# A change to a kernel

A Trainium2 kernel in raw Bass. Each change is traced through the code before it is run; then its result is given, and at the end why.

## The inputs

From the reference program:

~~~python
D_MODEL = 1024
BATCH = 1
SEQ = 256
DEPTH = 1
D_MIX = 2 * D_MODEL
ML_HEADS = 4
ML_DV = D_MODEL // ML_HEADS
ML_DQK = ML_DV // 2
ML_QK = ML_HEADS * ML_DQK
ML_WIDTH = ML_HEADS * ML_DV
SSM_WIDTH = D_MIX - ML_WIDTH
SSM_HEADDIM = 64
SSM_HEADS = SSM_WIDTH // SSM_HEADDIM
SSM_GROUPS = 4
SSM_STATE = 128
SSM_CONV_DIM = SSM_WIDTH + 2 * SSM_GROUPS * SSM_STATE
CONV_K = 5
CHUNK = 128
N_EXPERTS = 64
TOP_K = 8
N_EXPERT_GROUPS = 8
TOPK_GROUPS = 4
D_EXPERT = D_MODEL // 4
ROUTED_SCALE = 2.5
MOE_BLOCK = 512
LN_EPS = 1e-5
RMS_EPS = 1e-5
ALPHA = (2 * DEPTH) ** 0.25
BETA = (8 * DEPTH) ** -0.25
IN_SIZES = (ML_QK, ML_QK, ML_WIDTH, ML_WIDTH, 2 * ML_HEADS, 2 * ML_HEADS, SSM_WIDTH, SSM_CONV_DIM, 2 * SSM_HEADS)
IN_SCALES = (D_MODEL ** -0.5,) * 8 + (0.1 * D_MODEL ** -0.5,)
IN_SPLITS = tuple(int(s) for s in np.cumsum(IN_SIZES)[:-1])
D_IN_PROJ = sum(IN_SIZES)
kernel_name = 'hymba_mlstm_mamba2_moe_encoder_block'
~~~

The reference program's inputs, by name, type and shape:

~~~text
x: float32 [1, 256, 1024]
w_in: float32 [1, 1024, 6192]
ml_i_bias: float32 [1, 8]
ml_f_bias: float32 [1, 8]
ml_norm_w: float32 [1, 1024]
conv_w: float32 [1, 5, 2048]
conv_b: float32 [1, 2048]
dt_bias: float32 [1, 32]
a_log: float32 [1, 32]
d_skip: float32 [1, 16]
ssm_norm_w: float32 [1, 1024]
w_out: float32 [1, 2048, 1024]
ln1_g: float32 [1, 1024]
ln1_b: float32 [1, 1024]
w_router: float32 [1, 1024, 64]
router_bias: float32 [1, 64]
w_exp_gate: float32 [1, 64, 1024, 256]
w_exp_up: float32 [1, 64, 1024, 256]
w_exp_down: float32 [1, 64, 256, 1024]
w_sh_gate: float32 [1, 1024, 256]
w_sh_up: float32 [1, 1024, 256]
w_sh_down: float32 [1, 256, 1024]
ln2_g: float32 [1, 1024]
ln2_b: float32 [1, 1024]
~~~

## The kernel

This version passes the check below. Parts that the changes do not touch are left out, as marked.

~~~python
from contextlib import ExitStack
import concourse.bass as bass
from concourse import mybir
F32 = mybir.dt.float32
F32R = mybir.dt.float32r
BF16 = mybir.dt.bfloat16
I32 = mybir.dt.int32
ALU = mybir.AluOpType
ACT = mybir.ActivationFunctionType
AX_X = mybir.AxisListType.X
P = 128
D = 1024
S = 256
T = S // P
KD = D // P
H = 4
DV = D // H
# ... lines 18 to 25 left out
E = 64
# ... lines 27 to 29 left out
FE = D // 4
# ... lines 31 to 33 left out
R = P // 2
# ... lines 35 to 40 left out
KIB = 256
O_RING = 0
O_XT = 72 * KIB
O_XPAD = 80 * KIB
O_XBC = O_XPAD + CT * (S + 4)
O_V = O_XBC + CT * S
O_QK = O_V + T * H * (DV + 1)
O_ST = O_QK + 8 * KIB
# ... lines 49 to 62 left out
UNIT = 8 * KIB
CUNITS = 12
# ... lines 65 to 73 left out
STATIC_B = STATIC // 2
PER = 3
RJ = 8
LOOP0 = 5
EXTRA = 2
NARROW = 68
NJ = 144
PARTS = 3
PLACES = 20
PAIRED_FROM = 6
WHOLE_FROM = 10
SHARED_B = 10
SQUARES_AFTER = 1
SPLIT_K = 10
# ... lines 88 to 93 stand in the diff
    with ctx:
        def sem(name):
            return ctx.enter_context(nc.semaphore(name))
        def small(name, shape, dt=F32):
# ... lines 98 to 103 left out
        def at(off, *dims, rows=P):
# ... lines 105 to 107 left out
            v = arena[0:rows, off:off + n]
            if len(dims) == 2:
                v = v.rearrange("p (a b) -> p a b", a=dims[0])
            elif len(dims) == 3:
                v = v.rearrange("p (a b c) -> p a b c", a=dims[0], b=dims[1])
            return v
        bank = [ctx.enter_context(nc.psum_tensor(f"bank{i}", [P, 512], F32)) for i in range(8)]
        xT = at(O_XT, KD, S)
        unit = [at(O_RING + i * UNIT, UNIT) for i in range(RING_U)]
        PLACE_AT = [*[O_RING + i * UNIT for i in range(12)], *[O_W + i * UNIT for i in range(8)]]
        place = [at(o, UNIT) for o in PLACE_AT]
        assert len(place) == PLACES and UNIT == KD * 256 == 2 * D
# ... lines 120 to 122 left out
        xdt = at(O_XPAD, 2, T, D)
        ln1 = at(O_XPAD, 2, D)
# ... lines 125 to 127 left out
        osig = at(O_Z, T, D)
# ... lines 129 to 134 left out
        rows = [at(o, 2, 4, S) for o in (O_RING + 64 * KIB, O_XBC)]
# ... lines 136 to 171 left out
        y_hi = rounded("y_hi", O_ST, D)
        y_lo = rounded("y_lo", O_ST + D, D)
# ... lines 174 to 184 left out
        onehotT = [rounded(f"onehotT{i}", O_QK + 896 + 2 * T * NJ + i * 256, T, P) for i in range(2)]
        h_part = [nc.alloc_sbuf_tensor_at(f"h_part{i}", [P, T, D], BF16,
# ... lines 187 to 193 left out
        phhT = at(o_mo + 2 * P + 2 * FE, 2, P)
# ... lines 195 to 205 left out
        zb = small("zb", [P, P], BF16)
# ... lines 207 to 216 left out
        stat = small("stat", [P, 8, 6])
        mv = small("mv", [P, 8, 2])
        vv = small("vv", [P, 5, 16])
# ... lines 220 to 223 left out
        before = small("before", [P, P], BF16)
# ... lines 225 to 238 left out
        s_late = sem("s_late")
        s_ln2 = sem("s_ln2")
        s_xin = sem("s_xin")
        s_out = sem("s_out")
# ... lines 243 to 249 stand in the diff
        jobs_ready = sem("jobs_ready")
        prefix_ready = sem("prefix_ready")
        prefix_read = sem("prefix_read")
        perm_ready = sem("perm_ready")
# ... lines 254 to 309 left out
        slotT_read = sem("slotT_read")
        gu_ready = sem("gu_ready")
        silu_done = sem("silu_done")
        hidden_ready = sem("hidden_ready")
# ... lines 314 to 324 stand in the diff
        CPAIR, VSTEP, OSTEP, ZSTEP = 1, 13, 17, 21
        ZROWS = ((ZSTEP, ZSTEP + 1), (ZSTEP + 2,), (ZSTEP + 3,), ())
        ZUNIT = ZSTEP - CPAIR
        M_COL, M_COL2, M_ST, M_CB, M_XS, M_Y, M_SQ, M_H = 0, 1, 2, 6, 10, 14, 18, 20
        MIXED = ((SPLIT_K // 2 + 1, SPLIT_K // 2 + 1), (SPLIT_K // 2 + 2, SPLIT_K // 2 + 3))
        assert MIXED[1][1] == OUNITS
        SRC = {(d, t): [b for b, (bd, _, bt, _) in enumerate(BLOCKS) if (bd, bt) == (d, t)]
               for d in range(2) for t in range(T)}
        FIRST_LOADS = STATIC + RJ * LOOP0 + EXTRA
        FIRST_B = STATIC_B + PER * LOOP0 + EXTRA // 2 + T
        TURN_LOADS = 2 * RJ
        TURN_B = 2 * PER
        assert FIRST_B % 2 == 1
# ... lines 338 to 347 left out
        assert len(BATCHES) == FIRST_B and len(TURN) == TURN_B
        def shared(b, turn):
            return b - SHARED_B if turn is None and SHARED_B <= b < SHARED_B + T else None
        def routed(b, turn):
            if turn is not None:
                return turn * TURN_B + (FIRST_B - T + b)
            return b - min(max(b - SHARED_B, 0), T)
        def column(b, turn):
            if turn is None and b < FIRST_B:
                return BATCHES[b][1]
            if turn is None:
                return TURN[b - FIRST_B][1]
# ... lines 360 to 365 stand in the diff
            return TURN[(b if turn is not None else b - FIRST_B) % TURN_B][2]
        def loads_of(b, turn):
            w = width(b, turn)
            if shared(b, turn):
                return []
            if closes(b, turn) or (turn is None and b < PAIRED_FROM):
                return [[(part, q)] for part in range(PARTS) for q in range(w)]
            if turn is not None or b < WHOLE_FROM:
                return [[(0, q), (1, q)] for q in range(w)] + [[(2, q)] for q in range(w)]
            return [[(part, q) for part in range(PARTS)] for q in range(w)]
# ... lines 376 to 378 left out
        for turn, batches in ((None, FIRST_B), (0, TURN_B)):
            if turn is not None:
                before_turns = [fills[:], signals[:]]
            for b in range(batches):
                order[turn is None, b] = []
                for whole in loads_of(b, turn):
                    for i, third in enumerate(whole):
                        at_c = c % PLACES
                        if i == 0 or PLACE_AT[at_c] != PLACE_AT[at_c - 1] + UNIT:
                            first = at_c
                            signals[first] += 1
                            order[turn is None, b].append([])
                        order[turn is None, b][-1].append(third)
                        spot[(turn is None, b) + third] = (at_c, fills[at_c], first, signals[first])
                        fills[at_c] += 1
                        c += 1
        for part in range(PARTS):
            spot[True, SHARED_B + 1, part, 0] = spot[True, SHARED_B, part, 0]
        turn_fills, turn_signals = [[n - m for n, m in zip(x, y)] for x, y in zip((fills, signals), before_turns)]
        def home(b, turn, part, q):
            return spot[turn is None, b, part, q][0]
        def uses(b, turn, part, q):
            i, n, _, _ = spot[turn is None, b, part, q]
            return n if turn is None else turn * turn_fills[i] + n
        def signal(b, turn, part, q):
            return full[spot[turn is None, b, part, q][2]]
        def landed(b, turn, part, q):
            _, _, i, n = spot[turn is None, b, part, q]
            return n * 16 if turn is None else (turn * turn_signals[i] + n) * 16
        LN2_AT, RESULT = c % PLACES, (c + 1) % PLACES
        ln2 = place[LN2_AT].rearrange("p (i n) -> p i n", i=2)
        ytmp = place[RESULT].rearrange("p (t n) -> p t n", t=T)
# ... lines 411 to 413 left out
        def _(sp):
            for i in range(FIRST):
                k = slice(i * KD // FIRST, (i + 1) * KD // FIRST)
                sp.dma_start(wgi[:, k], a["wgi"][:, k]).then_inc(s_gatew[i], 16)
            sp.dma_start(unit[0][:, 0:UNIT // 2], a["wc"][0][:, 0:UNIT // 2]).then_inc(s_first, 16)
            sp.dma_start(unit[0][:, UNIT // 2:], a["wc"][0][:, UNIT // 2:]).then_inc(unit_full[0], 16)
            for u in range(1, UNITS):
                if u == 2:
                    sp.dma_start(ident[:], a["ident"]).then_inc(s_ident, 16)
                if u == CONV_AT:
                    sp.dma_start(at(O_CW, CT * TAPS), a["convw"]).then_inc(s_conv, 16)
                    sp.dma_start(convb[:], a["convb"]).then_inc(s_conv, 16)
                if u >= RING_U:
                    sp.wait_ge(proj_ready, u - RING_U + 2)
                if u < CUNITS:
                    src = a["wc"][u]
                elif u < ZUNIT:
                    src = a["wn"][u - CUNITS]
                elif u < CUNITS + RUNITS:
                    src = a["wc"][CUNITS + u - ZUNIT]
                else:
                    c = (u - CUNITS - RUNITS) * UNIT
                    src = a["wo"][:, c:c + UNIT]
                sp.dma_start(unit[u % RING_U], src).then_inc(unit_full[u % RING_U], 16)
            number = [sp.alloc_register(f"number{q}") for q in range(4)]
            def third(e, part):
                src = a["we"][e] if isinstance(e, int) else a["we"][bass.ds(e, 1)].rearrange("o p n -> (o p) n")
                return src[:, part * UNIT:(part + 1) * UNIT]
            def load_first(c):
                b, part, q = c // 6, c % 6 // 2, c % 2
                i = home(b, None, part, q)
                sp.dma_start(place[i], third(2 * b + q, part)).then_inc(signal(b, None, part, q), 16)
            def load_batch(b, turn):
                w = width(b, turn)
                jobs = []
                for q in range(0 if shared(b, turn) is not None else w):
                    c = column(b, turn) + q
                    sp.reg_load(number[q], eid[0:1, c:c + 1] if turn is None else eid[0:1, bass.ds(c, 1)])
# ... lines 452 to 458 stand in the diff
                            sp.wait_ge(free[home(b, turn, p, q)], uses(b, turn, p, q))
                    src = a["ws"]
                    if shared(b, turn) is None:
                        src = a["we"][bass.ds(jobs[q], 1)].rearrange("o p n -> (o p) n")
                    sp.dma_start(at(PLACE_AT[home(b, turn, part, q)], n * UNIT),
# ... lines 464 to 479 stand in the diff
            sp.wait_ge(ssm_ready, 3)
            load_first(14)
            sp.wait_ge(ssm_ready, 4)
            load_first(13)
            sp.wait_ge(decay_exp, FAMS * NB)
            load_first(15)
            sp.wait_ge(y_ready, 1)
            load_first(16)
            for u in range(4):
                sp.wait_ge(mix_used, u + 1)
                load_first(u)
            load_first(12)
            sp.wait_ge(y_ssm, G)
            load_first(17)
            sp.wait_ge(mix_used, 5)
            load_first(4)
            sp.wait_ge(mix_used, OUNITS)
            for u in range(5, RING_U):
                load_first(u)
            sp.wait_ge(h_ready, 2 * T)
            load_first(10)
            sp.wait_ge(logit_ready, T)
            load_first(9)
            sp.wait_ge(misc_ready, M_H + 4)
            sp.wait_ge(h_rest0, 2 * T)
            sp.wait_ge(h_part2, 3)
            load_first(11)
            sp.wait_ge(table_ready, 1)
            for b in range(STATIC_B, FIRST_B):
                load_batch(b, None)
            n_turns = sp.value_load(rounds[0:1, 0:1], min_val=1, max_val=6)
            with sp.Fori(0, n_turns) as j:
                for b in range(TURN_B):
                    load_batch(b, j)
# ... lines 514 to 522 stand in the diff
            nc.gpsimd.memset(xpad[:, :, 0:2], 0.0).then_inc(pads_ready, 1)
            nc.gpsimd.memset(xpad[:, :, S + 2:S + 4], 0.0).then_inc(pads_ready, 1)
            nc.gpsimd.memset(zb[:], 0.0).then_inc(pads_ready, 1)
            nc.gpsimd.memset(onesb[:], 1.0).then_inc(pads_ready, 1)
# ... lines 527 to 531 left out
            pool.dma_start(nrm, a["nrm"].to_broadcast([P, D])).then_inc(s_vec, 16)
# ... lines 533 to 537 left out
            def decay_rows(fam):
                i = ROWS_AT[fam]
                r0 = ML0 if fam == 0 else 4 * (fam - 1)
                pool.dma_start(rows[i], rows_hbm[:, :, r0:r0 + 4, :].to_broadcast([P, 2, 4, S])
                               ).then_inc(rows_full[i], 16)
                pool.wait_ge(rows_full[i], 16 * ROWS_AT[:fam + 1].count(i))
                for d, t in ((0, 0), (0, 1), (1, 0), (1, 1)):
                    c = rows[i][:, d, :, t * P:(t + 1) * P]
# ... lines 546 to 555 left out
            pool.dma_start(at(O_ST, T * D), a["x"]).then_inc(s_xin, 16)
# ... lines 557 to 560 left out
            pool.dma_start(at(O_XPAD, 2 * D), a["ln"][:, 0:2 * D].to_broadcast([P, 2 * D])).then_inc(s_late, 16)
# ... lines 562 to 569 left out
            def rest(t, c, count):
                pool.wait_ge(h_part0, count)
                nc.gpsimd.tensor_tensor(h_rest[:, t, c], h[:, t, c], h_part[0][:, t, c], ALU.subtract
                                        ).then_inc(h_rest0, 1)
            def third_part(t, c, count):
                pool.wait_ge(h_part1, count)
                nc.gpsimd.tensor_tensor(h_part[2][:, t, c], h_rest[:, t, c], h_part[1][:, t, c], ALU.subtract
                                        ).then_inc(h_part2, 1)
            halves = [slice(0, 512), slice(512, D)]
# ... lines 579 to 587 left out
            def pool_link(ins):
                ins.then_inc(s_pool, 1)
# ... lines 590 to 602 left out
        def _(pe):
# ... lines 604 to 642 left out
            for n in range(CPAIR + 4, CPAIR + 8):
                project_unit(n)
                if n == CPAIR + 4:
                    pe.wait_ge(s_ident, 16)
                    pe.wait_ge(em_ready, 1)
                    ps = misc(M_COL)
# ... lines 649 to 653 left out
                    ps = misc(M_COL2)
# ... lines 655 to 660 left out
            for hd in range(H):
                ps = misc(M_ST + hd)
# ... lines 663 to 671 left out
            for g in range(G):
                ps = misc(M_CB + g)
# ... lines 674 to 678 left out
            for m in range(4):
                ps = misc(M_XS + m)
# ... lines 681 to 706 left out
            for g in range(G):
# ... lines 708 to 718 left out
                for c in range(2):
                    ps = bank[6 + g % 2][:, c * S:(c + 1) * S]
                    for d, s, first, last in ((0, 0, True, False), (0, 1, False, False),
                                              (1, 0, False, False), (1, 1, False, True)):
                        for i in range(2):
# ... lines 724 to 732 left out
                            mm = nc.tensor.matmul(to, xdt[:, d, s, col:col + HP], mv_w, start=first, stop=last,
                                                  skip_group_check=True)
                mm.then_inc(ssm_ready, 1)
            def y_transpose(m):
                if m == 0:
                    pe.wait_ge(y_ready, 1)
                ps = misc(M_Y + m)
# ... lines 740 to 764 left out
            for k in range(SPLIT_K):
# ... lines 766 to 769 left out
                if k == SQUARES_AFTER:
                    pe.wait_ge(ones_ready, 1)
                    pe.wait_ge(sq_sum, G)
                    for m in range(2):
                        ps = misc(M_SQ + m)
# ... lines 775 to 782 left out
            def transposes(t):
                for half in range(2):
                    pe.wait_ge(h_ready, 2 * t + half + 1)
                    ps = misc(M_H + 2 * t + half)
# ... lines 787 to 841 left out
            def job_tables():
                pe.wait_ge(perm_ready, 1)
                pe.wait_ge(tokT_read, 1)
# ... lines 845 to 851 left out
            def gate_tables():
                pe.wait_ge(tokT_read, 2)
# ... lines 854 to 857 left out
            def gather(v, half):
                for k in range(4 * half, 4 * half + 4):
                    for t in range(T):
                        for i in range(3):
                            mm = nc.tensor.matmul(bank[1 + half][:, (k % 4) * P:(k % 4 + 1) * P],
                                                  h_part[i][:, t, k * P:(k + 1) * P], onehotb[v][:, t, :],
                                                  start=(t == 0 and i == 0), stop=(t == T - 1 and i == 2))
                mm.then_inc(gather_ready, 1)
            def gather_all(t, half):
                for k in range(4 * half, 4 * half + 4):
                    for i in range(3):
                        mm = nc.tensor.matmul(bank[1 + half][:, (k % 4) * P:(k % 4 + 1) * P],
# ... lines 870 to 881 stand in the diff
            gather(0, 0)
            prefixes()
            gather(0, 1)
            token_tables()
            def batch(b, turn, v):
                p = b if turn is None else turn * TURN_B + (FIRST_B + b)
                n = routed(b, turn)
# ... lines 889 to 894 stand in the diff
                rows = [slice(q * m, (q + 1) * m) for q in range(w)]
                def gather_next():
                    t_next = shared(b + 1, turn)
# ... lines 898 to 900 left out
                    if first:
# ... lines 902 to 904 left out
                    for half in range(2):
                        if half == 1 and not first:
                            pe.wait_ge(ylo_ready, n * 2 - 1)
# ... lines 908 to 910 left out
                            gather_all(t_next, half)
                if not first:
                    gather_next()
# ... lines 914 to 922 stand in the diff
                        job_tables()
                    for q in range(w):
                        mm = nc.tensor.matmul(bank[0][rows[q], :], hc[v][:, k, rows[q]],
                                              place[at_q[part][q]][:, c:c + 512],
                                              start=(k == 0), stop=(k == KD - 1))
                        if k % 4 == 3 and t_all != 0:
                            mm.then_inc(free[at_q[part][q]], 1)
                    if k == 4 and t_all is None:
                        if not first:
# ... lines 932 to 939 left out
                        cols = slice(c, c + w) if turn is None else bass.ds(c, w)
# ... lines 941 to 944 left out
                if t_all == 0:
                    mm.then_inc(sh_gu, 1)
                if scatters:
                    pe.wait_ge(ylo_ready, n * 2)
# ... lines 949 to 955 stand in the diff
                    gather_next()
                    gate_tables()
                    pe.wait_ge(gathered, 3)
                if t_all is None:
                    pe.wait_ge(slotT_read, n + 1)
                else:
                    pe.wait_ge(gathered, p * 2 + 3)
                pe.wait_ge(hidden_ready, p + 1)
                for f in range(2):
# ... lines 965 to 1012 stand in the diff
                k = slice(i * KD // FIRST, (i + 1) * KD // FIRST)
                act.dma_start(xT[:, k], a["xT"][:, k]).then_inc(s_gatew[i], 16)
            act.dma_start(rc[:], a["rc"]).then_inc(s_rc, 16)
# ... lines 1016 to 1019 left out
            def evac(n, dst, src, scale=1.0, func=ACT.Copy):
                act.wait_ge(proj_ready, n + 1)
                nc.scalar.activation(dst, src, func, scale=scale).then_inc(proj_evac, 1)
# ... lines 1023 to 1028 left out
            def decay_exps(fam, first=0, end=NB):
                for b, (d, s, t, diag) in list(enumerate(BLOCKS))[first:end]:
# ... lines 1031 to 1036 left out
                    for j in range(4):
                        ps = bank[2 + n % 2][:, j * P:(j + 1) * P]
                        hd = SH + j if fam == 0 else 4 * (fam - 1) + j
                        row = rows[ROWS_AT[fam]][:, d, j, t * P:(t + 1) * P]
                        if diag and d != t:
                            row = masked[ROWS_AT[fam]][:, d, j, :]
                        ex = nc.scalar.activation(ps, row, ACT.Exp,
# ... lines 1044 to 1073 left out
            nc.scalar.activation(vv[:, 1, 0:8], vv[:, 0, 0:8], ACT.Sqrt).then_inc(sqrt_done, 1)
# ... lines 1075 to 1102 left out
            def roots(c, count):
                act.wait_ge(var_ready, count)
                nc.scalar.activation(vv[:, 1, c], vv[:, 0, c], ACT.Sqrt)
                nc.scalar.activation(vv[:, 2, c], vv[:, 0, c], ACT.Copy, scale=-0.5).then_inc(sqrt_done, 1)
# ... lines 1107 to 1111 left out
            def first_part_of(t, c, count):
                act.wait_ge(h_ready, count)
                nc.scalar.activation(h_part[0][:, t, c], h[:, t, c], ACT.Copy).then_inc(h_part0, 1)
            def second_part_of(t, c, count):
                act.wait_ge(h_rest0, count)
                nc.scalar.activation(h_part[1][:, t, c], h_rest[:, t, c], ACT.Copy).then_inc(h_part1, 1)
# ... lines 1118 to 1131 left out
            def gather_copy(n, v, half):
                act.wait_ge(gather_ready, n)
                nc.scalar.activation(hc[v][:, 4 * half:4 * half + 4, :],
                                     bank[1 + half][:, :].rearrange("p (k c) -> p k c", k=4), ACT.Copy
# ... lines 1136 to 1139 left out
            nc.scalar.activation(rkT[0:E, :], bank[3][0:E, 0:S], ACT.Copy).then_inc(tokT_read, 1)
            nc.scalar.activation(gateT, bank[3][0:E, S:2 * S], ACT.Copy).then_inc(tokT_read, 1)
            def expert_batch(b, turn, v):
                p = b if turn is None else turn * TURN_B + (FIRST_B + b)
                q = width(b, turn) - 1
                n = routed(b, turn)
                first = turn is None and b == 0
                if not first:
# ... lines 1148 to 1151 left out
                else:
                    act.wait_ge(free[home(b, turn, 1, q)], uses(b, turn, 1, q) + 1)
                if not first:
                    act.wait_ge(hidden_ready, p)
                nc.scalar.activation(psg, bank[0][:, 0:FE], ACT.Silu).then_inc(silu_done, 1)
                if first:
                    gather_copy(3, 1, 0)
                    gather_copy(4, 1, 1)
                    act.wait_ge(rank_table, 2)
                    nc.scalar.activation(gateJ, bank[5][:, 0:T * NJ].rearrange("p (t q) -> p t q", t=T), ACT.Copy
                                         ).then_inc(gate_table, 1)
                if shared(b, turn) is not None:
# ... lines 1164 to 1171 stand in the diff
            with act.Fori(0, n_turns) as j:
                for b in range(TURN_B):
                    expert_batch(b, j, (FIRST_B + b) % 2)
            roots(slice(0, T), 4)
        @block.vector
        def _(dve):
            V = nc.vector
            chain = [0]
            def link(ins):
                ins.then_inc(s_dve, 1)
# ... lines 1182 to 1219 left out
            V.tensor_tensor(g_m, row_t, g_x, ALU.subtract).then_inc(em_arg, 1)
            dve.wait_ge(em_arg, 1)
            def misc_copy(m, dst, src):
                dve.wait_ge(misc_ready, m + 1)
                V.tensor_copy(dst, src).then_inc(misc_evac, 1)
# ... lines 1225 to 1228 left out
            def conv(c):
                link(V.tensor_scalar(xbc[:, c, :], xpad[:, c, 0:S], convw[:, c, 0:1], convb[:, c:c + 1],
                                     ALU.mult, ALU.add))
                for k in range(1, TAPS):
                    ins = V.scalar_tensor_tensor(out=xbc[:, c, :], in0=xpad[:, c, k:k + S],
# ... lines 1234 to 1237 left out
                ins.then_inc(conv_done, 1)
# ... lines 1239 to 1287 left out
            for t in range(T):
                for hd in range(H):
                    for d in range(2):
                        ps = ML_BANK[n % 4]
                        dst = hml[:, t, hd * DV:(hd + 1) * DV]
# ... lines 1293 to 1297 left out
                        if d == 0:
                            ins = V.tensor_scalar(dst, ps[:, 0:DV], dcol[:, 1:2], None, ALU.mult)
                        else:
                            ins = V.scalar_tensor_tensor(out=dst, in0=ps[:, 0:DV], scalar=dcol[:, 1:2], in1=dst,
                                                         op0=ALU.mult, op1=ALU.add)
                        ins.then_inc(ml_read, 1)
# ... lines 1304 to 1307 left out
            def rsqrt(c, count):
                dve.wait_ge(sqrt_done, count)
# ... lines 1310 to 1314 left out
            def ssm_out(g):
                dve.wait_ge(ssm_ready, g + 1)
                for c in range(2 * g, 2 * g + 2):
                    v = xbc[:, KD + c, :]
                    ins = V.scalar_tensor_tensor(out=v, in0=v, scalar=chan[:, c:c + 1],
                                                 in1=bank[6 + g % 2][:, c % 2 * S:(c % 2 + 1) * S],
                                                 op0=ALU.mult, op1=ALU.add)
                ins.then_inc(ssm_read, 1)
# ... lines 1323 to 1332 left out
            for i in range(8):
                ins = V.bn_stats(stat[:, i, :], hml[:, i // H, (i % H) * DV:(i % H + 1) * DV])
            link(ins)
            for i in range(8):
                ins = V.bn_aggr(mv[:, i, :], stat[:, i, :])
            link(ins)
            V.tensor_scalar(vv[:, 0, 0:8], mv[:, :, 1], EPS, None, ALU.add).then_inc(var_ready, 1)
# ... lines 1340 to 1348 left out
            V.tensor_tensor(hml[:, 1, 512:D], hml[:, 1, 512:D], ml_gate(3), ALU.mult).then_inc(y_ready, 1)
# ... lines 1350 to 1363 left out
            for m in range(2):
# ... lines 1365 to 1371 left out
                for g in range(2 * m, 2 * m + 2):
                    for c in range(2 * g, 2 * g + 2):
                        v = xbc[:, KD + c, :]
                        ins = V.scalar_tensor_tensor(out=v, in0=v, scalar=chan[:, KD + c:KD + c + 1],
                                                     in1=inv_s[m][:, g % 2 * S:(g % 2 + 1) * S],
                                                     op0=ALU.mult, op1=ALU.mult)
                    ins.then_inc(y_ssm, 1)
            def rsqrt_of(t, count):
                dve.wait_ge(sqrt_done, count)
# ... lines 1381 to 1384 left out
            def layer_norm():
                for t in range(T):
# ... lines 1387 to 1393 left out
                    V.tensor_scalar(vv[:, 0, t:t + 1], mv[:, t, 1:2], EPS, None, ALU.add).then_inc(var_ready, 1)
# ... lines 1395 to 1405 left out
            def top_k(t):
                dve.wait_ge(score_ready, t + 1)
                link(V.tensor_tensor(choice, score[:, t, :], rbias[:], ALU.add))
                for g in range(EG):
                    ins = V.max(top8[:, g, :], choice[:, g * 8:(g + 1) * 8])
# ... lines 1411 to 1432 left out
            V.tensor_tensor(h_part[2][:, 1, :], h_rest[:, 1, :], h_part[1][:, 1, :], ALU.subtract).then_inc(h_part2, 1)
            dve.wait_ge(rank_ready, 1)
            for t in range(T):
                ins = V.scalar_tensor_tensor(out=rk[:, t, :], in0=bank[3][:, 128 + t * E:128 + (t + 1) * E],
                                             scalar=1.0, in1=selb[:, t, :], op0=ALU.add, op1=ALU.mult)
            ins.then_inc(rk_ready, 1)
# ... lines 1439 to 1451 left out
            count, jobs, pre, turns = pc[:, 0:1], pc[:, 1:3], pc[:, 3:7], pc[:, 7:10]
# ... lines 1453 to 1460 left out
            V.tensor_copy(jobs_b[0:E, :], jobs).then_inc(jobs_ready, 1)
# ... lines 1462 to 1492 left out
            def expert_batch(b, turn, v):
                p = b if turn is None else turn * TURN_B + (FIRST_B + b)
# ... lines 1495 to 1497 left out
                is_routed = shared(b, turn) is None
                if is_routed:
# ... lines 1500 to 1503 left out
                    V.tensor_copy(onehotT[v][:], bank[1][:, 0:S].rearrange("p (t s) -> p t s", t=T)
                                  ).then_inc(slotT_read, 1)
                after = b + 2
                if shared(after, turn) is None:
# ... lines 1508 to 1510 left out
                    one_hot(p + 2, v, w2, table, slice(c, c + w2) if turn is None else bass.ds(c, w2))
                dve.wait_ge(silu_done, p + 1)
                if is_routed:
                    dve.wait_ge(slotT_read, n + 1)
                V.scalar_tensor_tensor(out=phh, in0=psg, scalar=gcol if is_routed else 1.0 / ALPHA, in1=bank[0][:, FE:2 * FE],
# ... lines 1516 to 1536 stand in the diff
            link(ins)
            V.tensor_scalar(vv[:, 0, 0:T], mv[:, 0:T, 1], EPS / ALPHA ** 2, None, ALU.add).then_inc(var_ready, 1)
            dve.wait_ge(var_ready, 4)
            def centre(t):
                for half in range(2):
                    c = slice(half * 512, (half + 1) * 512)
                    ins = V.scalar_tensor_tensor(out=ytmp[:, t, c], in0=bank[4 + 2 * t + half][:, :],
                                                 scalar=mv[:, t, 0:1], in1=ln2[:, 0, c], op0=ALU.subtract,
                                                 op1=ALU.mult)
                return ins
            dve.wait_ge(s_ln2, 16)
            link(centre(0))
            rsqrt(slice(0, T), 4)
# ... lines 1550 to 1557 stand in the diff
    import numpy as np
    f = np.float32
    v = {k: np.asarray(x) for k, x in v.items()}
    x = v["x"][0]
    w = v["w_in"][0]
    q0, k0, v0, o0, i0, f0, z0, c0, d0 = 0, 512, 1024, 2048, 3072, 3080, 3088, 4112, 6160
    rows = lambda m: m.reshape(-1, P, m.shape[1]).transpose(1, 0, 2)
    out = {}
    out["x"] = rows(x).reshape(P, T * D)
    out["xT"] = rows(x.T)
    wgi = np.zeros((D, 2, R), f)
    rc = np.zeros((R, RC), f)
    rc[:, 2] = NEG
    for d in range(2):
        m = slice(RD * d + ML0, RD * d + ML0 + H)
        s = slice(RD * d, RD * d + SH)
# ... lines 1574 to 1588 left out
    xbc_order = np.concatenate([np.arange(D, CH), np.arange(D)])
# ... lines 1590 to 1637 left out
~~~

## The check

Each version is built for the chip and then run in the instruction-level simulator with its race detector on. The run must end, and the outputs must be finite and agree with the reference within bounds. A version can fail by a data race, a semaphore race, a deadlock, NaN or inf, wrong values, a read of memory that it has not written, or a refusal by the build. The simulator fills memory that was never written with NaN and refuses most reads of bytes that still belong to an earlier tile.

## Change 1, to the kernel above

~~~diff
--- before.py
+++ after.py
@@ -88,6 +88,7 @@
 TABLES_K = 4
 ROUTE_PE = (4, 12, 5)
 LAST = 4
+IDLE_PE = 6
 NPK = 24
 def build(nc, a, out):
     ctx = ExitStack()
@@ -243,7 +244,9 @@
         s_pk = sem("s_pk")
         full = [sem(f"full{i}") for i in range(PLACES)]
         free = [sem(f"free{i}") for i in range(PLACES)]
-        last_down = [sem(f"last_down{q}") for q in range(LAST)]
+        last_up = sem("last_up")
+        last_down = sem("last_down")
+        last_piece = sem("last_piece")
         rk_ready = sem("rk_ready")
         tokT_ready = sem("tokT_ready")
         tokT_read = sem("tokT_read")
@@ -314,11 +317,16 @@
         hidT_ready = sem("hidT_ready")
         hidT_read = sem("hidT_read")
         down_ready = sem("down_ready")
+        down_piece = sem("down_piece")
+        yhi_piece = sem("yhi_piece")
+        ylo_piece = sem("ylo_piece")
+        moe_first = sem("moe_first")
         yhi_ready = sem("yhi_ready")
         ylo_ready = sem("ylo_ready")
         moe_ready = sem("moe_ready")
         out_ready = [sem(f"out_ready{t}") for t in range(T)]
         s_dve = sem("s_dve")
+        STORES = ((slice(0, D),), (slice(0, 512), slice(512, D)))
         ML_BANK = [bank[i] for i in (6, 7, 4, 5)]
         GU = slice(0, KD * 512)
         DOWN = slice(KD * 512, KD * 512 + 2 * D)
@@ -360,6 +368,8 @@
             return turn * RJ + (TURN[b % TURN_B][1] + b // TURN_B * RJ)
         def closes(b, turn):
             return turn is not None and b == TURN_B - 1
+        def flushes(b, turn):
+            return closes(b, turn) or (turn is None and b == FIRST_B - 1)
         def width(b, turn):
             if turn is None and b < FIRST_B:
                 return BATCHES[b][2]
@@ -452,7 +462,7 @@
                     jobs.append(sp.snap(number[q], min_val=0, max_val=E - 1))
                 for whole in order[turn is None, b]:
                     (part, q), n = whole[0], len(whole)
-                    if closes(b, turn) and part == PARTS - 1:
+                    if closes(b, turn) and part > 0:
                         break
                     for p, _ in whole:
                         if turn is not None or uses(b, turn, p, q):
@@ -464,16 +474,24 @@
                                  src[:, part * UNIT:(part + n) * UNIT]).then_inc(signal(b, turn, part, q), 16)
                 if not closes(b, turn):
                     return
-                for half in range(2):
-                    c = slice(half * D, (half + 1) * D)
+                for part in (1, 2):
+                    for half in range(2):
+                        c = slice(half * D, (half + 1) * D)
+                        for q in range(w):
+                            i = home(b, turn, part, q)
+                            dst, src = place[i][:, c], third(jobs[q], part)[:, c]
+                            if half == 0:
+                                sp.wait_ge(free[i], uses(b, turn, part, q))
+                                sp.dma_start(dst, src).then_inc(last_up if part == 1 else last_down, 16)
+                            elif part == 1:
+                                sp.dma_start(dst, src).then_inc(full[i], 16)
+                for piece in range(2):
+                    c = slice(piece * 256, (piece + 1) * 256)
                     for q in range(w):
-                        i = home(b, turn, PARTS - 1, q)
-                        dst, src = place[i][:, c], third(jobs[q], PARTS - 1)[:, c]
-                        if half == 0:
-                            sp.wait_ge(free[i], uses(b, turn, PARTS - 1, q))
-                            sp.dma_start(dst, src).then_inc(last_down[q], 16)
-                        else:
-                            sp.dma_start(dst, src).then_inc(full[i], 16)
+                        i = home(b, turn, 2, q)
+                        dst, src = [m[:, D:2 * D].rearrange("p (f n) -> p f n", f=2)[:, :, c]
+                                    for m in (place[i], third(jobs[q], 2))]
+                        sp.dma_start(dst, src).then_inc(last_piece if piece == 0 else full[i], 16)
             assert PARTS * STATIC == PLACES - 2
             sp.wait_ge(decay_exp, 4 * NB)
             load_first(8)
@@ -514,9 +532,10 @@
             sp.wait_ge(free[LN2_AT], n_turns * turn_fills[LN2_AT] + before_turns[0][LN2_AT])
             sp.dma_start(place[LN2_AT], a["ln"][:, 2 * D:4 * D].to_broadcast([P, 2 * D])).then_inc(s_ln2, 16)
             for t in range(T):
-                sp.wait_ge(out_ready[t], 1)
-                sp.dma_start(out[0, t * P:(t + 1) * P, :], ytmp[:, t, :]).then_inc(s_out, 16)
-            sp.wait_ge(s_out, 16 * T)
+                for i, c in enumerate(STORES[t]):
+                    sp.wait_ge(out_ready[t], i + 1)
+                    sp.dma_start(out[0, t * P:(t + 1) * P, c], ytmp[:, t, c]).then_inc(s_out, 16)
+            sp.wait_ge(s_out, 16 * sum(len(c) for c in STORES))
         @block.gpsimd
         def _(pool):
             nc.gpsimd.memset(vext[:, :, :, DV:DV + 1], 1.0).then_inc(pads_ready, 1)
@@ -870,12 +889,16 @@
                                               h_part[i][:, t, k * P:(k + 1) * P], identb[:],
                                               start=(i == 0), stop=(i == 2))
                 mm.then_inc(gather_ready, 1)
-            def scatter(t, v, first=False):
+            def scatter(t, v, halves=(0, 1), first=False):
                 for part in (y_hi, y_lo):
-                    for half in range(2):
-                        nc.tensor.matmul(bank[4 + 2 * t + half][:, :], onehotT[v][:, t, :],
-                                         part[:, half * 512:(half + 1) * 512],
-                                         start=(first and part is y_hi), stop=False, skip_group_check=True)
+                    for half in halves:
+                        mm = nc.tensor.matmul(bank[4 + 2 * t + half][:, :], onehotT[v][:, t, :],
+                                              part[:, half * 512:(half + 1) * 512],
+                                              start=(first and part is y_hi), stop=False, skip_group_check=True)
+                return mm
+            def idle_products(count):
+                for i in range(count):
+                    nc.tensor.matmul(bank[3][:, :], zb[:], h_part[0][:, 0, 0:512], start=True, stop=True)
             idle_front(ROUTE_PE[2])
             pe.wait_ge(h_part2, 3)
             pe.wait_ge(onehot_ready, 1)
@@ -889,6 +912,7 @@
                 first = turn is None and b == 0
                 t_all = shared(b, turn)
                 scatters = not first and shared(b - 1, turn) is None
+                left = (1,) if turn is not None and b == 0 else (0, 1)
                 w = width(b, turn)
                 m = P // w
                 at_q = [[home(b, turn, part, q) for q in range(w)] for part in range(PARTS)]
@@ -914,9 +938,15 @@
                     pe.wait_ge(hidden_ready, p)
                 for k in range(KD):
                     part, c = k // 4, k % 4 * 512
-                    if c == 0:
+                    if k == 4 and closes(b, turn):
+                        pe.wait_ge(last_up, (turn + 1) * (16 * LAST))
+                    elif c == 0 or (k == 6 and closes(b, turn)):
+                        if k == 6:
+                            pe.wait_ge(ylo_ready, n * 2)
+                            idle_products(IDLE_PE)
                         for q in range(w):
                             pe.wait_ge(signal(b, turn, part, q), landed(b, turn, part, q))
+                    if c == 0:
                         if first:
                             pe.wait_ge(gathered, part + 1)
                     if first and k == TABLES_K:
@@ -949,7 +979,7 @@
                     if turn is None and b == 1:
                         pe.wait_ge(table_ready, 1)
                         pe.wait_ge(gate_table, 1)
-                    scatter(0, 1 - v, turn is None and b == 1)
+                    scatter(0, 1 - v, left, turn is None and b == 1)
                 elif not first:
                     residual(b - SHARED_B - 1)
                 if first:
@@ -965,48 +995,65 @@
                     mm = nc.tensor.transpose(bank[1][:, f * P:(f + 1) * P], phh[:, f * P:(f + 1) * P], ident[:])
                 mm.then_inc(hidT_ready, 1)
                 if scatters:
-                    scatter(1, 1 - v, turn is None and b == 1)
+                    scatter(1, 1 - v, left, turn is None and b == 1)
                 pe.wait_ge(hidT_read, p + 1)
                 pe.wait_ge(gathered, p * 2 + 4)
-                for q in range(w):
-                    if closes(b, turn):
-                        pe.wait_ge(last_down[q], (turn + 1) * 16)
-                    else:
+                if closes(b, turn):
+                    pe.wait_ge(last_down, (turn + 1) * (16 * LAST))
+                else:
+                    for q in range(w):
                         pe.wait_ge(signal(b, turn, 2, q), landed(b, turn, 2, q))
-                for half in range(2):
-                    if half == 1 and first:
-                        pe.wait_ge(tokT_read, 2)
-                    if half == 1 and closes(b, turn):
-                        for q in range(w):
-                            pe.wait_ge(signal(b, turn, 2, q), landed(b, turn, 2, q))
+                def down(ps, c, n, last=False):
                     for f in range(2):
                         for q in range(w):
+                            mm = nc.tensor.matmul(ps[rows[q], 0:n], phhT[:, f, rows[q]],
+                                                  place[at_q[2][q]][:, c + f * 512:c + f * 512 + n], start=(f == 0), stop=(f == 1))
+                            if last and f == 1:
+                                mm.then_inc(free[at_q[2][q]], 1)
+                    return mm
+                if t_all is not None:
+                    for half in range(2):
+                        for f in range(2):
                             c = half * D + f * 512
-                            if t_all is None:
-                                mm = nc.tensor.matmul(bank[2 + half][rows[q], :], phhT[:, f, rows[q]],
-                                                      place[at_q[2][q]][:, c:c + 512], start=(f == 0), stop=(f == 1))
-                            else:
-                                mm = nc.tensor.matmul(bank[4 + 2 * t_all + half][:, :], phhT[:, f, :],
-                                                      place[at_q[2][q]][:, c:c + 512], start=False, stop=False,
-                                                      skip_group_check=True)
-                            if half == 1 and f == 1 and t_all != 0:
-                                mm.then_inc(free[at_q[2][q]], 1)
-                    if half == 0 and t_all is None:
-                        mm.then_inc(down_ready, 1)
+                            mm = nc.tensor.matmul(bank[4 + 2 * t_all + half][:, :], phhT[:, f, :],
+                                                  place[at_q[2][0]][:, c:c + 512], start=False, stop=False,
+                                                  skip_group_check=True)
+                    if t_all != 0:
+                        mm.then_inc(free[at_q[2][0]], 1)
+                    return
+                down(bank[2], 0, 512).then_inc(down_ready, 1)
+                if first:
+                    pe.wait_ge(tokT_read, 2)
+                if not closes(b, turn):
+                    down(bank[3], D, 512, last=True)
+                if flushes(b, turn):
+                    pe.wait_ge(ylo_ready, n * 2 + 1)
+                    for t in range(T):
+                        scatter(t, v, (0,)).then_inc(moe_first, 1)
+                if closes(b, turn):
+                    pe.wait_ge(last_piece, (turn + 1) * (16 * LAST))
+                    down(bank[0], D, 256).then_inc(down_piece, 1)
+                    for q in range(w):
+                        pe.wait_ge(signal(b, turn, 2, q), landed(b, turn, 2, q))
+                    down(bank[3], D + 256, 256, last=True)
+                    pe.wait_ge(ylo_piece, turn + 1)
             for b in range(FIRST_B):
                 batch(b, None, b % 2)
             n_turns = pe.value_load(rounds[0:1, 0:1], min_val=1, max_val=6)
             with pe.Fori(0, n_turns) as j:
                 for b in range(TURN_B):
                     batch(b, j, (FIRST_B + b) % 2)
-            for half in range(2):
-                pe.wait_ge(ylo_ready, n_turns * (2 * TURN_B) + (2 * (FIRST_B - T) - 1 + half))
-                c = slice(half * 512, (half + 1) * 512)
+            for piece in range(2):
+                if piece:
+                    pe.wait_ge(ylo_ready, n_turns * (2 * TURN_B) + 2 * (FIRST_B - T))
+                c = slice(piece * 256, (piece + 1) * 256)
                 for t in range(T):
-                    nc.tensor.matmul(bank[4 + 2 * t + half][:, :], onehotT[0][:, t, :], y_hi[:, c],
+                    nc.tensor.matmul(bank[5 + 2 * t][:, c], onehotT[0][:, t, :], y_hi[:, 512:][:, c],
                                      start=False, stop=False, skip_group_check=True)
-                    nc.tensor.matmul(bank[4 + 2 * t + half][:, :], onehotT[0][:, t, :], y_lo[:, c],
-                                     start=False, stop=True, skip_group_check=True).then_inc(moe_ready, 1)
+                    mm = nc.tensor.matmul(bank[5 + 2 * t][:, c], onehotT[0][:, t, :], y_lo[:, 512:][:, c],
+                                          start=False, stop=True, skip_group_check=True)
+                    if piece:
+                        mm.then_inc(moe_ready, 1)
         @block.scalar
         def _(act):
             for i in range(FIRST):
@@ -1164,8 +1211,14 @@
                     return
                 act.wait_ge(down_ready, n + 1)
                 nc.scalar.activation(y_hi[:, 0:512], bank[2][:, :], ACT.Copy).then_inc(yhi_ready, 1)
+                if closes(b, turn):
+                    act.wait_ge(down_piece, turn + 1)
+                    nc.scalar.activation(y_hi[:, 512:768], bank[0][:, 0:256], ACT.Copy).then_inc(yhi_piece, 1)
                 act.wait_ge(free[home(b, turn, 2, q)], uses(b, turn, 2, q) + 1)
-                nc.scalar.activation(y_hi[:, 512:D], bank[3][:, :], ACT.Copy).then_inc(yhi_ready, 1)
+                if closes(b, turn):
+                    nc.scalar.activation(y_hi[:, 768:D], bank[3][:, 0:256], ACT.Copy).then_inc(yhi_ready, 1)
+                else:
+                    nc.scalar.activation(y_hi[:, 512:D], bank[3][:, :], ACT.Copy).then_inc(yhi_ready, 1)
             for b in range(FIRST_B):
                 expert_batch(b, None, b % 2)
             n_turns = act.value_load(rounds[0:1, 0:1], min_val=1, max_val=6)
@@ -1516,21 +1569,32 @@
                                        op0=ALU.mult, op1=ALU.mult).then_inc(hidden_ready, 1)
                 dve.wait_ge(hidT_ready, p + 1)
                 V.tensor_copy(phhT, bank[1][:, 0:2 * P].rearrange("p (f s) -> p f s", f=2)).then_inc(hidT_read, 1)
-                for half in range(2 if is_routed else 0):
-                    dve.wait_ge(yhi_ready, n * 2 + (half + 1))
-                    c = slice(half * 512, (half + 1) * 512)
-                    V.tensor_tensor(y_lo[:, c], bank[2 + half][:, :], y_hi[:, c].bitcast(F32),
-                                    ALU.subtract).then_inc(ylo_ready, 1)
+                if not is_routed:
+                    return
+                def rest_of_y(c, ps):
+                    return V.tensor_tensor(y_lo[:, c], ps, y_hi[:, c].bitcast(F32), ALU.subtract)
+                dve.wait_ge(yhi_ready, n * 2 + 1)
+                rest_of_y(slice(0, 512), bank[2][:, :]).then_inc(ylo_ready, 1)
+                if closes(b, turn):
+                    for t in range(T):
+                        dve.wait_ge(moe_first, turn * T + (T + t + 1))
+                        V.bn_stats(stat[:, 2 * t, :], bank[4 + 2 * t][:, :])
+                    dve.wait_ge(yhi_piece, turn + 1)
+                    rest_of_y(slice(512, 768), bank[0][:, 0:256]).then_inc(ylo_piece, 1)
+                dve.wait_ge(yhi_ready, n * 2 + 2)
+                if closes(b, turn):
+                    rest_of_y(slice(768, D), bank[3][:, 0:256]).then_inc(ylo_ready, 1)
+                else:
+                    rest_of_y(slice(512, D), bank[3][:, :]).then_inc(ylo_ready, 1)
             for b in range(FIRST_B):
                 expert_batch(b, None, b % 2)
             n_turns = dve.value_load(rounds[0:1, 0:1], min_val=1, max_val=6)
             with dve.Fori(0, n_turns) as j:
                 for b in range(TURN_B):
                     expert_batch(b, j, (FIRST_B + b) % 2)
-            for half in range(2):
-                for t in range(T):
-                    dve.wait_ge(moe_ready, 2 * half + t + 1)
-                    ins = V.bn_stats(stat[:, 2 * t + half, :], bank[4 + 2 * t + half][:, :])
+            for t in range(T):
+                dve.wait_ge(moe_ready, t + 1)
+                ins = V.bn_stats(stat[:, 2 * t + 1, :], bank[5 + 2 * t][:, :])
             link(ins)
             for t in range(T):
                 ins = V.bn_aggr(mv[:, t, :], stat[:, 2 * t:2 * t + 2, :].rearrange("p a b -> p (a b)"))
@@ -1550,8 +1614,9 @@
             for t in range(T):
                 if t == 1:
                     link(centre(1))
-                V.scalar_tensor_tensor(out=ytmp[:, t, :], in0=ytmp[:, t, :], scalar=vv[:, 3, t:t + 1],
-                                       in1=ln2[:, 1, :], op0=ALU.mult, op1=ALU.add).then_inc(out_ready[t], 1)
+                for c in STORES[t]:
+                    V.scalar_tensor_tensor(out=ytmp[:, t, c], in0=ytmp[:, t, c], scalar=vv[:, 3, t:t + 1],
+                                           in1=ln2[:, 1, c], op0=ALU.mult, op1=ALU.add).then_inc(out_ready[t], 1)
 NAMES = ["wgi", "xT", "wc", "wn", "wo", "ws", "we", "before", "rc", "ident", "negm", "convw", "convb", "chan", "rbias",
          "nrm", "ln", "x", "wr", "pk"]
 def layout(**v):
~~~

### Trace

1. The diff in order.
- `IDLE_PE = 6`.
- `last_down` becomes one semaphore; `last_up`, `last_piece`, `down_piece`, `yhi_piece`, `ylo_piece`, `moe_first` and `STORES` are new.
- `flushes` is added.
- `load_batch` splits parts 1 and 2 of the closing batch into halves, and the last half into two 256-column pieces.
- Output stores go from 2 to 3.
- `scatter` gains `halves`; `idle_products` writes bank 3.
- `batch`: `left`, new waits at k=4 and k=6, `down` into banks 2, 3 and 0, and an early half-0 scatter into banks 4 and 6.
- Tail: pieces into banks 5 and 7.
- ACT and DVE: piece copies, early `bn_stats`, split final stores.

2. Constants. `PARTS * STATIC == PLACES - 2` gives STATIC=6 and STATIC_B=3. FIRST_B = 3+15+1+2 = 21, TURN_B=6, T=2. Batches 10 and 11 are shared, so 19 of the first 21 are routed. The closing batch is b=5 of a turn with v=(21+5)%2=0. Its 4·3=12 loads fit in distinct places of the 20.

3. Does the `break` at `part > 0` leave a load out? For a closing batch `loads_of` gives single thirds in order of part, so part 0 is loaded by the loop. Parts 1 and 2 follow by hand: half 0 of part 1 to `last_up`, half 1 to `full[i]`; half 0 of part 2 to `last_down`, piece 0 to `last_piece`, piece 1 to `full[i]`. Each `full[i]` still gets one 16, as `landed` counts. The single `free[i]` wait precedes every write to that place on SP.

4. Do the bytes match the waits? Part 1 holds k=4..7 at 512 columns each, so half 0 (1024 columns) is k=4,5. PE waits `last_up` at k=4 and `full` at k=6. In part 2, `down(bank[2], 0, 512)` reads 0..1023, the `last_down` half. `down(bank[0], D, 256)` reads D..D+255 and D+512..D+767; the DMA view `(f n)` with f=2 and c=0:256 is exactly those. The second piece reads D+256 and D+768 onward, which are the `full` bytes.

5. Can shared DMA semaphores be met early? `last_up` gets 4·16=64 per turn and PE waits (turn+1)·64, the total of everything issued so far, so no partial count passes. The Trainium skill's DMA page warns of two transfers in flight on one semaphore when the wait is below their total; that is not this case. Homes are the same in each turn, so the next turn's first such DMA waits on `free[i]`, whose count includes this turn's closing use. That increment follows the wait on PE. The same holds for `last_down` and `last_piece`, whose places are freed only by the final `down`.

6. Idle products write bank 3 at k=6. The readers of bank 3 are the previous batch's ACT and DVE copies. `pe.wait_ge(ylo_ready, n * 2)` stands directly before. First turn: n at b=5 is 24, so 48, and DVE makes two increments per routed batch. `zb` and `h_part[0]` are both BF16 and long since written. Their start flag clears bits in bank 3 only, while the open sum is in bank 0. Lines 932 to 939 and 941 to 944 are left out, so a table in bank 3 cannot be excluded in print; the visible slot table is read from bank 1.

7. Is bank 0 free for a down piece? Its readers are Silu and the DVE hidden product. PE has passed `hidden_ready, p + 1`, which follows both. `psg` is written by ACT and its printed use needs no bank 0 bytes afterwards. After the piece, ACT reads bank 0, then `yhi_piece`, then DVE reads it and raises `ylo_piece`. PE ends the batch with `ylo_piece, turn + 1`, before the next gate/up product writes bank 0. The two readers are ordered as well, so no collision arises there.

8. Are the y buffers safe? ACT overwrites `y_hi[:, 512:768]` after `down_piece`. The previous batch's scatters of half 1 came earlier on PE, and matmuls complete in order. DVE's previous read is covered by `ylo_ready, n*2`. `y_lo` is written after `yhi_piece`, so it inherits that order.

9. Is half 0 scattered exactly once? At b=20, n=18, PE waits `ylo_ready` 37 and scatters half 0 with `onehotT[v]`. Turn 0, b=0 takes `left=(1,)` with `1-v`, the same one-hot. b=1 to b=5 each scatter both halves of their predecessors. b=5 flushes its own half 0, and the next turn's b=0 again takes only half 1. After the last turn only half 1 remains, done with `onehotT[0]`, matching v=0. Overwriting half 0 of `y_hi` next batch needs a later `down_ready`, behind these scatters.

10. Early `bn_stats`: `moe_first` is 2 after b=20. Turn 0 waits 3 and 4, turn j waits 2j+3 and 2j+4, and each scatter pair adds one per t. PE next writes banks 4 and 6 in the following turn, after `ylo_piece`, which DVE raises after both reads. Banks 4 and 6 are different, so the t=0 read does not meet the t=1 scatter. The last turn leaves `stat` 0 and 2 final; the tail fills 1 and 3; `link(ins)` precedes `bn_aggr`.

11. Does missing `stop=True` on banks 4 and 6 matter? The PSUM page says `last_mm` has no observable effect and permits a synchronised mid-group read. The matmuls carry `skip_group_check=True`. A builder objection to the read is not shown by any line.

12. Cycle check in the closing batch: PE down 2, ACT y_hi, DVE y_lo (2n+1), PE flush, DVE stats. PE then needs `last_piece`, whose DMAs depend only on earlier `free` counts. PE down 0, ACT `yhi_piece`, DVE `ylo_piece`. PE down 3 raises `free`, ACT then DVE finish. PE's last wait needs only `ylo_piece`. No cycle.

13. Tail. Piece 0 is covered by the last `ylo_piece`. Piece 1 waits n_turns·12+38, all routed increments. `moe_ready` now reaches 2, and DVE waits 1 and 2. `ytmp` is still written only after `moe_ready`, behind every PE place read.

14. Shared batches: `down_ready` is not raised and free on t=1 only, as before; `return` skips no flush, since b=20 is routed. The `tokT_read` wait stays before bank 3 in the first batch.

15. Stores: `out_ready[0]` reaches 1, `out_ready[1]` reaches 2, waits are i+1, and slices are disjoint. `s_out` waits 48 for three DMAs. Net semaphores grow by 3; the total is not printed.

16. Weighing: no fault followed. The riskiest new access is the reuse of bank 0 for a down piece, closed by `pe.wait_ge(ylo_piece, turn + 1)`; residual doubt lies in the hidden table lines around bank 3 and in the unstopped groups. The forecast is that the version passes.

Verdict before the run: it passes the check (chance of passing: 86 in 100).

### Result

The version passed the check. It also gave the right result on a Trainium2 chip.

## Why change 1 passed

A near version failed with a data race:

~~~text
PsumBankConflict: PSUM bank conflict (core 0): PE WRITE(bank3) and the earlier DVE READ(bank3) both use PSUM bank 3, partitions 0-31, and nothing orders them: the earlier instruction is DVE instruction #602 and engine PE is only synchronized with DVE instructions through #601.
Prior Instruction I-7401 : DVE TensorTensor wait:S[yhi_ready]>=R[DVE_tmp_7398] out=[dt.float32r@y_lo_55_set+512:[[1024, 128], [1, 512]]] in=[dt.float32@bank3_set:[[512, 128], [1, 512]], dt.float32@y_hi_54_set+512:[[1024, 128], [1, 512]]] op=AluOpType.subtract  update:S[ylo_ready]++1
[cut]
~~~

From that version to this one:

~~~diff
--- before.py
+++ after.py
@@ -943,4 +943,5 @@
                     elif c == 0 or (k == 6 and closes(b, turn)):
                         if k == 6:
+                            pe.wait_ge(ylo_ready, n * 2)
                             idle_products(IDLE_PE)
                         for q in range(w):
~~~

The easiest place to break is `idle_products(IDLE_PE)`. In the closing batch it writes bank 3 inside the gate/up loop, at k=6. Bank 3 still belongs to the previous batch until DVE has run `rest_of_y(slice(512, D), bank[3][:, :])`. The older wait `if scatters: pe.wait_ge(ylo_ready, n * 2)` stands after the loop, too late for this write. The version keeps it right with `pe.wait_ge(ylo_ready, n * 2)` directly before the call. In turn 0 that is 48, which is both increments of the 24 routed batches before it.

The near version lacks only that line. Its message names a PE write of bank 3 against the DVE subtract that reads bank 3 and raises `ylo_ready`, with PE synchronized only through #601, one instruction short of #602. The last printed wait on `ylo_ready` before it, in `gather_next`, is `pe.wait_ge(ylo_ready, n * 2 - 1)`. It likely accounts for #601 as the half-0 subtract.

The deciding rule is in the message and in the Trainium skill's PSUM page: two engines must not touch one bank and quadrant at once, so PSUM is guarded by bank. The products' values are never read, but their write still conflicts. The other borrowed bank, bank 0, is closed by `pe.wait_ge(ylo_piece, turn + 1)`.

The trace in hindsight. The forecast was right. Step 6 decided it: it asked who still reads bank 3, quoted the wait directly before the idle products, and counted 48, which recounts as 2·24. It did not note that the existing `scatters` wait comes only after the loop. The run settles the doubts over left-out table lines around bank 3, over `bn_stats` on groups without `stop=True`, and over the unprinted semaphore total: the version passed the check, and the chip gave the right result too. Step 2's 12 loads rest on a width of 4 for the closing batch; the table behind it is left out and only `LAST` suggests it. The bank 3 clearance in step 6 also rested partly on left-out lines, as the step said.

To carry over. When filler matmuls are added in the middle of a loop, treat their unused output as a real PSUM write: find the last reader of that bank in the previous batch, and check that a wait covering that reader stands before the filler and not merely later in the same batch.
